# A change to a kernel

A Trainium2 kernel in raw Bass. Each change is traced through the code before it is run; then its result is given, and at the end why.

## The inputs

From the reference program:

~~~python
D_MODEL = 1024
BATCH = 1
SEQ = 1024
DEPTH = 1
DEC_BATCH = 8
DEC_SEQ = 1
PAST_LEN = 1024
PAGE_SIZE = 128
M_HEADS = 4
M_DQK = 64
M_DV = 128
M_CHUNK = 64
GATE_CAP = 15.0
N_HEADS = 8
N_KV = 2
HEAD_DIM = 64
HPG = N_HEADS // N_KV
CMP_BLOCK = 32
SEL_BLOCK = 64
TOP_K = 16
WINDOW = 512
Q_BLOCK = 128
ROPE_DIM = HEAD_DIM // 4
ROPE_THETA = 500000.0
D_FF = ((8 * D_MODEL // 3 + 255) // 256) * 256
EPS = 1e-6
NEG = -1e30
MQK = M_HEADS * M_DQK
MV = M_HEADS * M_DV
NQ = N_HEADS * HEAD_DIM
NKV = N_KV * HEAD_DIM
SPLITS = (('mq', MQK), ('mk', MQK), ('mv', MV), ('mo', MV), ('mi', M_HEADS), ('mf', M_HEADS),
          ('nq', NQ), ('nkv', 6 * NKV), ('ng', 3 * N_HEADS), ('ga', D_MODEL), ('gb', D_MODEL))
D_IN = sum(n for _, n in SPLITS)
kernel_name = 'hybrid_mlstm_nsa_decode_step'
~~~

The reference program's inputs, by name, type and shape:

~~~text
x_prompt: float32 [1, 1024, 1024]
x_sample: float32 [8, 1, 1024]
c_prompt: float32 [1, 1024]
c_sample: float32 [8, 1024]
cache_cmp_kv: float32 [1, 80, 128, 2, 2, 64]
cache_slc_kv: float32 [1, 80, 128, 2, 2, 64]
cache_win_kv: float32 [1, 8, 512, 2, 2, 64]
state_mlstm_C: float32 [1, 8, 4, 64, 128]
state_mlstm_n: float32 [1, 8, 4, 64]
state_mlstm_m: float32 [1, 8, 4]
page_table: int32 [8, 8]
g_pre_mix: float32 [1, 1024]
g_post_mix: float32 [1, 1024]
g_pre_ffn: float32 [1, 1024]
g_post_ffn: float32 [1, 1024]
w_ada: float32 [1, 1024, 6144]
b_ada: float32 [1, 6144]
w_in: float32 [1, 1024, 4896]
b_in: float32 [1, 4896]
mlstm_norm_w: float32 [1, 512]
w_cmp_k: float32 [1, 32, 64]
w_cmp_v: float32 [1, 32, 64]
w_proj_a: float32 [1, 512, 1024]
w_proj_b: float32 [1, 512, 1024]
w_out: float32 [1, 1024, 1024]
w_up: float32 [1, 1024, 5632]
w_down: float32 [1, 2816, 1024]
~~~

## The kernel

This version passes the check below. Parts that the changes do not touch are left out, as marked.

~~~python
from contextlib import ExitStack
import itertools
import numpy as np
import concourse.bass as bass
from concourse import mybir
ALU = mybir.AluOpType
ACT = mybir.ActivationFunctionType
AX = mybir.AxisListType
F32 = mybir.dt.float32
FR = mybir.dt.float32r
I32 = mybir.dt.int32
P = 128
D = 1024
KD = D // P
# ... lines 15 to 27 left out
DFF = 2816
KF = DFF // P
EPS = 1e-6
# ... lines 31 to 33 left out
MIX = C_GA
B_KV, B_NG = C_KV - C_NQ, C_NG - C_NQ
PA = C_NQ // 4
BW = 261
# ... lines 38 to 44 left out
def constants():
# ... lines 46 to 72 left out
    at, n = {}, 0
    for k, v in parts.items():
        at[k] = (n, n + v.shape[1])
        n += v.shape[1]
    return np.concatenate([v.astype(np.float32) for v in parts.values()], axis=1), at
# ... lines 78 to 91 left out
def build(nc, t, outs):
    (y_prompt, y_sample, cmp_prompt, slc_prompt, win_prompt, C_prompt, n_prompt, m_prompt,
     cmp_sample, slc_sample, win_sample, C_sample, n_sample, m_sample) = outs
    with ExitStack() as ctx:
# ... lines 96 to 110 left out
        ss = sb("ss", [P, 9])
        rstd = sb("rstd", [P, 9])
# ... lines 113 to 115 left out
        for name, shape in (("xn", [P, 2, D]), ("hT", [P, KD, TOK]), ("arena", [P, ARENA])):
# ... lines 117 to 119 left out
        def fr(name, within, at, *shape):
            return nc.alloc_sbuf_tensor_at(name, [P, *shape], FR, offset=place[within] + 4 * at)
        def room(at, *shape, rows=P):
            n = int(np.prod(shape))
            assert at + n <= ARENA, (at, shape)
            v = arena[0:rows, at:at + n]
            if len(shape) == 2:
                v = v.rearrange("p (a b) -> p a b", a=shape[0])
            if len(shape) == 3:
                v = v.rearrange("p (a b c) -> p a b c", a=shape[0], b=shape[1])
            return v
        xin = room(0, NT, D)
        xs = room(NT * D, D, rows=NS)
        cin = room(NT * D + D, D, rows=9)
        vrows = room(NT * D + 2 * D, P, rows=96)
        wada = [room(NT * D + 2 * D + P + s * KD * 512, KD, 512) for s in range(3)]
# ... lines 136 to 155 left out
        at = NT * MIX + MIX
        yaT = room(at, MH, TOK)
        at += MH * TOK
        ybT = room(at, NH * HD // P, TOK)
        at_nsa = at + NH * HD // P * TOK
        def take(rows, *shape):
            nonlocal at
            v = room(at, *shape, rows=rows)
            at += int(np.prod(shape))
            return v
        at = NT * MIX + 2 * MIX + 2 * KD * BW
# ... lines 167 to 184 left out
        at = at_nsa
# ... lines 186 to 192 left out
        at = at_nsa + 3520
        wck, wcv = take(P, HD), take(P, HD)
        gah = take(P, MF)
        at_free = at
# ... lines 197 to 235 left out
        for x_, (j, k, e) in enumerate(items):
            mine = []
# ... lines 238 to 244 left out
            for x, blocks in enumerate(groups):
                b = (first + x) % 2
                mine.append((b, blocks, used[b]))
                used[b] += 1
            fills_T[x_] = (mine, tuple(used))
            if x_ + 2 < NI and items[x_ + 2][1] is None:
                fill_q(items[x_ + 2][0])
# ... lines 252 to 261 left out
        at = 21568
# ... lines 263 to 266 left out
        assert at <= NT * MIX, at
        SR = NS * NH
        at = at_nsa
# ... lines 270 to 277 left out
        assert at <= at_free - 2 * HD - MF, at
        at = at_free
# ... lines 280 to 285 left out
        assert at <= 37984, at
        at = 37984
# ... lines 288 to 292 left out
        ylo = room(37984, D, rows=NS)
        sT_, sC = room(8256, DQ, DV), room(6 * TOK, DQ, DV)
        x1_dram = nc.dram_tensor("x1", [SEQ, D], F32, kind="Internal").ap()
        x1s_dram = nc.dram_tensor("x1_samples", [NS, D], F32, kind="Internal").ap()
# ... lines 297 to 309 left out
        def chains_ahead(u):
            return 2 * u + gates_ahead(u)
        def mg_bank(c):
            return 6 + c % 2
        def mg_weights(load):
            return wmg[(load - 1) % 2] if load else wmg0
        def mg_landed(load):
            return s_wmg[1 - load % 2], sum(16 * (2 + len(gates_of(x))) for x in range(load % 2, load + 1, 2))
        aT = room(0, KF, TOK)
        groups3 = [(0, 1, 2), (3, 4, 5), (6, 7, 8)]
        KN = (KD, KF)
        slots = [[("arena", x) for x in (20544, 35936, 33888)], [("hT", s * 2048) for s in range(4)]]
        slots[1].append(("arena", 35808))
        rw_raw = [[room(x, D) for _, x in slots[0]],
                  [hT[:, :, :].rearrange("p a b -> p (a b)")[:, x:x + D] for _, x in slots[1][:4]] + [room(slots[1][4][1], D)]]
# ... lines 325 to 330 stand in the diff
        xr = [[room((12352, 29600)[r] + j * D, D) for j in range(3)] for r in range(2)]
        Gp = [room((15424, 32672)[r], D) for r in range(2)]
        Gsm = [room((16448, 33696)[r], D, rows=NS) for r in range(2)]
        diag = [room((17472, 34720)[r], D) for r in range(2)]
        junk = room(17472, D)
        h_hi, h_lo = fr("h_hi", "hT", 0, KD, TOK), fr("h_lo", "arena", 25504, KD, TOK)
        hraw = [room(18496 + s * D, KD, P) for s in range(2)]
        hraw_s = room(24896, KD, NS)
        wup_at = (22704, 33760, 4 * TOK)
        wup = [room(x, 2 * KD, P) for x in wup_at]
        wup_lo = [fr(f"wup_lo{j}", "arena", x, 2 * KD, P) for j, x in enumerate(wup_at)]
        wup_hi = [fr("wup_hi0", "arena", 35808, 2 * KD, P), fr("wup_hi1", "xn", 0, 2 * KD, P), fr("wup_hi2", "arena", 6 * TOK, 2 * KD, P)]
        sil = [room(24960, TG), mnormB[:, 0:TG]]
        s_const, s_vrow, s_x = (sem(n) for n in ("const_c", "vrow_bmix", "x"))
        s_ada = [sem(f"ada{s}") for s in range(3)]
        s_ada_used = sem("ada_used")
        s_cT, s_vT, s_cS = sem("cT_ps"), sem("vT_ps"), sem("cT_silu")
        s_modps, s_mod, s_ss, s_ms, s_sd = (
            sem(n) for n in ("mod_ps", "mod", "ss", "meansq", "std"))
# ... lines 350 to 376 left out
        s_mgps, s_mgact, s_mgmul, s_mgdve = (sem(n) for n in ("merge_ps", "merge_sig", "merge_mul", "merge_dve"))
# ... lines 378 to 385 left out
        s_rhi, s_rlo, s_ra, s_rused = sem("rows_w_hi"), sem("rows_w_lo"), sem("rows_a"), sem("rows_used")
        s_yps, s_ytsq, s_ytdve, s_out, s_ss2, s_ylo = (
# ... lines 388 to 396 left out
        LAST = (8, 6, 7)
        def turn(rnd, n):
            return 9 * rnd + (6 + LAST.index(n) if rnd and n >= 6 else n) + 1
        def freed(eng, rnd, step):
            g, k = divmod(step, KN[rnd])
            if k < KN[rnd] - 1:
                eng.wait_ge(s_rused, (0, 3 * (KN[0] - 1))[rnd] + g * (KN[rnd] - 1) + k + 1)
            else:
                eng.wait_ge(s_yps, 9 * rnd + 3 * (g + 1))
        def rw_at(rnd, step):
            return 4 if rnd and step == 0 else step % RW[rnd]
        def rw_count(rnd, step):
            s = step % RW[rnd]
            before = len(range(s, 3 * KN[0], RW[0])) if rnd and s < RW[0] else 0
            return s_rw[s], 16 * (before + step // RW[rnd] + 1)
# ... lines 412 to 445 left out
        def _(sp):
# ... lines 447 to 622 left out
            load_keys(7)
            load_merge(5)
            for b in range(4):
                load_values(b)
            load_merge(6)
            load_merge(7)
            for b in range(4, NS):
                load_values(b)
            sp.wait_ge(s_newwin, 16)
            sp.wait_ge(s_rows, 16 * 10)
            w_out = t["w_out"][0].rearrange("(k p) n -> p k n", p=P)
            w_up = t["w_up"][0].rearrange("(k p) n -> p k n", p=P)
            w_down = t["w_down"][0].rearrange("(k p) n -> p k n", p=P)
            def load_rows(rnd, step):
                w = (w_out, w_down)[rnd]
# ... lines 638 to 647 stand in the diff
                else:
                    x, dst = (t["x_sample"][:, 0, :], x1s_dram)[rnd], xr[rnd][n % 3][0:NS, :]
                sp.dma_start(dst, x).then_inc(s_xr[n % 3], 16)
            def store(rnd, n):
                if rnd == 0:
                    sp.wait_ge(s_out, n + 1)
                    dst, src = (x1_dram[n * P:(n + 1) * P, :], yt[0][n % 4]) if n < NT else (x1s_dram, yt[0][n % 4][0:NS, :])
                    sp.dma_start(dst, src).then_inc(s_stored[n % 3], 16)
                else:
                    sp.wait_ge(s_out, turn(1, n))
                    dst, src = ((y_prompt[0, n * P:(n + 1) * P, :], xr[1][n % 3]) if n < NT
                                else (y_sample[:, 0, :], xr[1][n % 3][0:NS, :]))
                    sp.dma_start(dst, src).then_inc(s_stored[n % 3], 16)
            def load_up(col, s, place):
                sp.dma_start(wup[place][:, 0:8, :], w_up[:, :, bass.ds(col, P)]).then_inc(s_wl[s], 16)
# ... lines 663 to 665 left out
            sp.wait_ge(s_yb, 1)
            for step in range(3):
                load_rows(0, step)
            for load in range(10, 16):
                load_merge(load)
            sp.wait_ge(*mg_done(15))
            for n in groups3[0]:
                load_x(0, n)
            for g in range(3):
                for k in range(KD):
                    step = g * KD + k
                    if step >= 3:
                        load_rows(0, step)
                    if step == 3 * KD - 1:
                        sp.wait_ge(s_ra, 3 * KD)
# ... lines 681 to 687 stand in the diff
            sp.wait_ge(s_hsplit, 9)
            load_up(P, 1, 1)
            with sp.Fori(1, KF // 2) as i:
                for s in range(2):
                    sp.wait_ge(s_upps, i * 6 + (3 * s - 3))
                    load_up(i * 2 * P + s * P, s, s)
            sp.wait_ge(s_upps, 3 * KF - 3)
            load_rows(1, 0)
            sp.wait_ge(s_upps, 3 * KF)
            for step in range(1, 5):
                load_rows(1, step)
            for j in range(3):
                sp.wait_ge(s_stored[j], 16 * 3)
            for n in groups3[0]:
                load_x(1, n)
            for g in range(3):
                for k in range(KF):
                    step = g * KF + k
                    if step >= 5:
                        load_rows(1, step)
                    if g and 4 <= k < 7:
                        store(1, groups3[g - 1][k - 4])
                    if g and 7 <= k < 10:
                        n = groups3[g][k - 7]
                        sp.wait_ge(s_stored[n % 3], 16 * (3 + n // 3))
                        load_x(1, n)
            for n in LAST:
# ... lines 715 to 718 left out
        def _(pool):
# ... lines 720 to 762 left out
            for lo, heads in ((C_NQ, NH), (C_KV, NKV), (C_KV + 256, NKV), (C_KV + 512, NKV)):
# ... lines 764 to 771 left out
                nc.gpsimd.tensor_tensor(x1, tmp[0], tmp[1], ALU.subtract)
# ... lines 773 to 790 left out
            def split_a(rnd, step):
# ... lines 792 to 796 left out
                if rnd == 0 and g == 0:
                    pool.wait_ge(s_mgdve, 2 * k + 2)
# ... lines 799 to 801 left out
                if rnd == 1 and step < 3:
                    pool.wait_ge(s_upps, 3 * KF if step == 2 else 3 * KF - 3)
                    pool.wait_ge(s_updve, 3 * KF + 2 if step == 2 else 8)
                if step >= 3:
                    freed(pool, rnd, step - 3)
# ... lines 807 to 810 left out
                if g == 2:
                    nc.gpsimd.tensor_tensor(hi[:, 288:296], src[:, k, SEQ:TOK], hi[:, 256:264], ALU.subtract)
                    n, cols = 256, slice(768, SEQ)
                nc.gpsimd.tensor_tensor(lo[:, 0:n], src[:, k, cols], hi[:, 0:n], ALU.subtract).then_inc(s_ra, 1)
            def split_h(n):
# ... lines 816 to 824 left out
                nc.gpsimd.tensor_tensor(h_lo[:, :, cols], raw, h_hi[:, :, cols], ALU.subtract).then_inc(s_hsplit, 1)
            for g in range(3):
                for k in range(KD):
                    split_a(0, g * KD + k)
                    if g and k == 5:
                        split_h(groups3[g - 1][0])
                    if g and k == 7:
                        split_h(groups3[g - 1][1])
# ... lines 833 to 837 left out
            for step in range(3 * KF):
                split_a(1, step)
        @block.scalar
        def _(act):
# ... lines 842 to 845 left out
            def x_sq(n):
# ... lines 847 to 850 left out
                nc.scalar.activation(xn[0:r, n % 2, :], x, ACT.Square, accum_out=ss[0:r, n:n + 1]).then_inc(s_ss, 1)
                act.wait_ge(s_ms, n + 1)
                nc.scalar.activation(rstd[:, n:n + 1], rstd[:, n:n + 1], ACT.Sqrt).then_inc(s_sd, 1)
# ... lines 854 to 875 left out
            with act.Fori(0, NT // 2) as i:
                for s in range(2):
                    act.wait_ge(s_qkps, i * 4 + (2 * s + 1))
                    act.wait_ge(s_st, i * 2 + (s + 1))
                    nc.scalar.activation(qT[s], ps[0:DQK, 0, :].rearrange("p (h t) -> p h t", h=MH), ACT.Copy, scale=DQK ** -0.5)\
# ... lines 881 to 884 left out
                    nc.scalar.activation(qeT[s], ps[0:DQK, 0, :].rearrange("p (h t) -> p h t", h=MH), ACT.Copy, scale=DQK ** -0.5)\
# ... lines 886 to 891 left out
            nc.scalar.activation(hn, hn, ACT.Sqrt).then_inc(s_hsd, 1)
# ... lines 893 to 899 left out
            for c in range(NT):
                act.wait_ge(s_yT, c + 1)
                nc.scalar.activation(yaT[:, :, c * P:(c + 1) * P], ps[:, YTB[c % 4], :].rearrange("p (h t) -> p h t", h=MH), ACT.Copy)\
# ... lines 903 to 921 left out
            def att_out(j, i):
                act.wait_ge(s_pv, pv_before(j, 2 * i + 1) + 1)
                nc.scalar.activation(ybT[:, j, i * P:(i + 1) * P], ps[:, 6, 0:P], ACT.Copy).then_inc(s_comb, 1)
            def scaled_q(out, src):
                return nc.scalar.activation(out, src, ACT.Copy, scale=HD ** -0.5)
# ... lines 927 to 942 left out
            def samples_act(n):
# ... lines 944 to 951 left out
                if 3 <= n <= 18 and n % 2:
# ... lines 953 to 956 left out
                    nc.scalar.activation(pT[:, 0:512], ps[:, 4, :], ACT.Copy).then_inc(s_pga, 1)
                if 3 <= n <= 18 and n % 2 == 0:
                    b = (n - 4) // 2
                    act.wait_ge(s_pgps, 2 * b + 2)
                    nc.scalar.activation(wT, ps[:, 4, :], ACT.Copy).then_inc(s_pga, 1)
                if n == 6:
                    act.wait_ge(s_sh2, 1)
                    nc.scalar.activation(hg[:, 9:10], hg[:, 9:10], ACT.Sqrt).then_inc(s_shd, 1)
                if n == 19:
                    for turn, x, j in ((1, Scm, 0), (2, Swn, 2)):
                        act.wait_ge(s_softm, turn)
                        nc.scalar.activation(x, x, ACT.Exp, bias=small[:, j:j + 1], accum_out=small[:, 4 + j:5 + j]).then_inc(s_softe, 1)
                if n == 22:
                    act.wait_ge(s_softm, 3)
                    nc.scalar.activation(Ssl, Ssl, ACT.Exp, bias=small[:, 1:2], accum_out=small[:, 5:6]).then_inc(s_softe, 1)
                if n == 24:
                    act.wait_ge(s_sPT, 1)
# ... lines 974 to 980 stand in the diff
                    act.wait_ge(s_mgps, c + 1)
                    if u:
                        act.wait_ge(s_mgdve, u)
                    nc.scalar.activation(sgm[j], ps[:, mg_bank(c), 0:TG], ACT.Sigmoid,
                                         bias=vecT[:, 48 + 8 * j + m:49 + 8 * j + m]).then_inc(s_mgact, 1)
                samples_act(2 * u + 1)
                samples_act(2 * u + 2)
                if 18 <= u < 21:
                    rows_hi(0, u - 18)
            def rows_sq(rnd, n):
                r, b = (P if n < NT else NS), 2 * (n % 3)
                act.wait_ge(*((s_yps, turn(rnd, n)) if n < NT else (s_ylo, rnd + 1)))
                if n >= 4:
                    if rnd == 0:
                        for j in ((n - 4,) if n < 6 else range(3)):
                            act.wait_ge(s_stored[j], 16 * (n // 3))
                        act.wait_ge(s_xn2, n - 3)
                    else:
                        act.wait_ge(s_out, 9 + n - 3)
                nc.scalar.activation(yt[rnd][n % 4][0:r, :], ps[0:r, b:b + 2, :].rearrange("p b c -> p (b c)"), ACT.Square,
                                     accum_out=ss[0:r, n:n + 1]).then_inc(s_ytsq, 1)
            def rows_sqrt(count, g):
                act.wait_ge(s_ms, 8 + count)
                nc.scalar.activation(rstd[:, 3 * g:3 * g + 3], rstd[:, 3 * g:3 * g + 3], ACT.Sqrt).then_inc(s_sd, 1)
            def x1_sq(n):
                r = P if n < NT else NS
                act.wait_ge(s_out, n + 1)
                if n:
                    act.wait_ge(s_ss2, n)
                nc.scalar.activation(junk[0:r, :], yt[0][n % 4][0:r, :], ACT.Square, accum_out=ss[0:r, n:n + 1]).then_inc(s_ss2, 1)
            def h2_act(n):
                b = 4 if n == 7 else 6
                act.wait_ge(s_hT, n + 1)
                if n >= 2:
                    act.wait_ge(s_hsplit, n - 1)
                for k in range(KD // 2):
# ... lines 1017 to 1022 stand in the diff
            for g in range(3):
                for k in range(KD):
                    step = g * KD + k
                    if step >= 3:
                        rows_hi(0, step)
# ... lines 1028 to 1033 stand in the diff
                        rows_sqrt(2 + 2 * (g - 1), g - 1)
                    if k == 2:
                        x1_sq(mine[0])
                    if k == 3:
                        x1_sq(mine[1])
                        x1_sq(mine[2])
                        rows_sqrt(3 + 2 * (g - 1), g - 1)
                    if k >= 5:
                        h2_act(mine[k - 5])
            def w_hi(s, count, place):
                act.wait_ge(s_wl[s], count)
                nc.scalar.activation(wup_hi[place][:, :, :], wup[place], ACT.Copy).then_inc(s_whi, 1)
            def silu(u, count):
# ... lines 1047 to 1061 stand in the diff
                    for q in range(3):
                        u = s * 3 + q
                        if q == 2 and not (last and s):
                            w_hi(1 - s, i * 32 + (32 + 32 * s), 1 - s)
                        silu(u, i * 6 + u)
                        if last and u == 3:
                            rows_hi(1, 0)
            up_act(0)
            with act.Fori(1, KF // 2 - 1) as i:
                up_act(i)
            up_act(KF // 2 - 1, last=True)
            for g in range(3):
                for k in range(KF):
                    if g or k:
                        rows_hi(1, g * KF + k)
# ... lines 1077 to 1086 stand in the diff
            own = Tally(s_dve)
            def step(ins):
                ins.then_inc(s_dve, 1)
                own.n += 1
                dve.wait_ge(s_dve, own.value())
            nc.vector.memset(ss[:, :], 1.0).then_inc(s_ss, 1)
            dve.wait_ge(s_vT, 1)
            step(nc.vector.tensor_copy(vecT[:, :], ps[:, 6, 0:96]))
            def ada_take(c):
                dve.wait_ge(s_ada_used, c + 1)
                if c >= 2:
                    dve.wait_ge(s_modps, c - 1)
                nc.vector.tensor_copy(mod_row(c), ps[:, ada_banks(c)[0], :]).then_inc(s_modrow, 1)
            def mod_take(lo, hi):
                at = (lo - NC1) * 36 if lo >= NC1 else 0
                dve.wait_ge(s_modps, hi)
                return nc.vector.tensor_tensor(modT[:, 4 * lo:4 * hi, :],
                                               ps[:, ada_banks(lo)[1], at:at + 36 * (hi - lo)].rearrange("p (m c) -> p m c", c=9),
# ... lines 1105 to 1107 left out
            def prep(n):
                x, r = (xin[:, n, :], P) if n < NT else (xs, NS)
                dve.wait_ge(s_ss, n + 2)
                nc.vector.tensor_scalar(rstd[:, n:n + 1], ss[:, n:n + 1], 1.0 / D, EPS, ALU.mult, ALU.add).then_inc(s_ms, 1)
                dve.wait_ge(s_sd, n + 1)
                step(nc.vector.reciprocal(rstd[:, n:n + 1], rstd[:, n:n + 1]))
                if n >= 2:
                    dve.wait_ge(s_xT, n - 1)
                nc.vector.tensor_scalar(xn[0:r, n % 2, :], x, rstd[0:r, n:n + 1], None, ALU.mult).then_inc(s_xn, 1)
# ... lines 1117 to 1140 left out
            def take_mix(n, bank, cols):
# ... lines 1142 to 1145 left out
                elif n == NT:
# ... lines 1147 to 1170 left out
            taken = itertools.count()
# ... lines 1172 to 1176 left out
            def rope(rows, pm, lead, which):
                for lo, heads in which:
# ... lines 1179 to 1196 left out
                    nc.vector.tensor_tensor(x1, tmp[0], tmp[1], ALU.subtract)
# ... lines 1198 to 1210 left out
            nc.vector.scalar_tensor_tensor(lf, lf, 0.0, gtmp, ALU.min, ALU.subtract).then_inc(s_gate, 1)
# ... lines 1212 to 1217 left out
            step(nc.vector.tensor_tensor(aR, iR, bR, ALU.subtract))
# ... lines 1219 to 1229 left out
            nc.vector.tensor_tensor(row[:, 5, :], row[:, 3, :], row[:, 4, :], ALU.subtract).then_inc(s_rowsb, 1)
# ... lines 1231 to 1235 left out
            nc.vector.tensor_tensor(emR, bR, nmxR, ALU.subtract).then_inc(s_bR, 1)
# ... lines 1237 to 1260 left out
            def m_back(c):
# ... lines 1262 to 1271 left out
                step(nc.vector.reciprocal(dn, dn))
# ... lines 1273 to 1300 left out
            nc.vector.tensor_scalar(hn, hn, 1.0 / DV, EPS, ALU.mult, ALU.add).then_inc(s_h, 1)
# ... lines 1302 to 1308 left out
            step(nc.vector.reciprocal(hn, hn))
# ... lines 1310 to 1354 left out
            def cmp_scale(t):
# ... lines 1356 to 1360 left out
                step(nc.vector.reciprocal(flat, flat))
# ... lines 1362 to 1364 left out
            def att_rec(t):
# ... lines 1366 to 1370 left out
                nc.vector.reciprocal(rec[:, u % 4:u % 4 + 1], rsum[:, u % 4:u % 4 + 1]).then_inc(s_rec, 1)
# ... lines 1372 to 1385 left out
            def samples_dve(n):
                if n == 0:
                    dve.wait_ge(s_smp, 16 * 33)
                    for x in (sg, hg):
                        step(nc.vector.tensor_tensor(x[:, 6:7], x[:, 1:2], x[:, 2:3], ALU.add))
                        step(nc.vector.tensor_tensor(x[:, 3:4], x[:, 6:7], x[:, 0:1], ALU.max))
                        nc.vector.tensor_tensor(x[:, 4:5], x[:, 0:1], x[:, 3:4], ALU.subtract)
                        step(nc.vector.tensor_tensor(x[:, 5:6], x[:, 6:7], x[:, 3:4], ALU.subtract))
# ... lines 1394 to 1437 left out
                if n == 6:
# ... lines 1439 to 1444 left out
                    step(nc.vector.reciprocal(hg[:, 8:9], hg[:, 8:9]))
# ... lines 1446 to 1448 left out
                    nc.vector.tensor_scalar(hg[:, 9:10], hg[:, 9:10], 1.0 / DV, EPS, ALU.mult, ALU.add).then_inc(s_sh2, 1)
                if n == 8:
                    dve.wait_ge(s_shd, 2)
                    step(nc.vector.reciprocal(hg[:, 9:10], hg[:, 9:10]))
# ... lines 1453 to 1468 left out
                if n == 20:
                    dve.wait_ge(s_softe, 1)
                    step(nc.vector.reciprocal(small[:, 8:9], small[:, 4:5]))
# ... lines 1472 to 1486 left out
                if n == 23:
                    dve.wait_ge(s_softe, 3)
                    step(nc.vector.reciprocal(small[:, 4:7], small[:, 4:7]))
                    step(nc.vector.tensor_tensor(small[:, 4:7], small[:, 4:7], sgt, ALU.mult))
                    for j, x in ((0, Scm), (1, Ssl), (2, Swn)):
                        ins = nc.vector.tensor_scalar(x, x, small[:, 4 + j:5 + j], None, ALU.mult)
                    step(ins)
                    dve.sem_inc(s_soft, 1)
                if n == 24:
                    dve.wait_ge(s_sPT, 1)
                    nc.vector.tensor_copy(PTw[:, 0:256], ps[:, 5, 0:256])
                    nc.vector.tensor_copy(PTw[0:NCMP, 256:320], ps[0:NCMP, 5, 256:320])
                    nc.vector.tensor_copy(PTw[0:NS, 320:448], ps[0:NS, 5, 320:448]).then_inc(s_sPTe, 1)
                if n == 32:
                    dve.wait_ge(s_sps, SP_O)
                    for h in range(NH):
                        g, odd = h // HPG, h % 2
                        ins = nc.vector.tensor_copy(ybT[odd * HD:(odd + 1) * HD, h // 2, SEQ:TOK],
                                                    ps[g * HD:(g + 1) * HD, 0, h:SR:NH])
                    ins.then_inc(s_yb, 1)
# ... lines 1507 to 1513 stand in the diff
                ins.then_inc(s_diag, 1)
            def G_copy(rnd, samples):
                dve.wait_ge(s_Gps, 2 * rnd + 1 + samples)
                if samples:
                    src, dst = ps[0:NS, GB[rnd]:GB[rnd] + 2, :], Gsm[rnd]
                else:
                    src, dst = ps[:, GB[rnd]:GB[rnd] + 2, :], Gp[rnd]
                step(nc.vector.tensor_copy(dst, src.rearrange("p b c -> p (b c)")))
                dve.sem_inc(s_Gsb, 1)
            samples_dve(0)
            for u, (m, q, load) in enumerate(mg_units):
                samples_dve(2 * u + 1)
                mg, ready = merT[:, m, q * TG:(q + 1) * TG], 0 not in gates_of(load)
                for j in range(2):
                    c = chains_ahead(u + 1) - 2 + j
                    dve.wait_ge(s_mgps, c + 1)
                    if ready and j == 0:
                        if u:
                            dve.wait_ge(s_mgdve, u)
# ... lines 1533 to 1541 left out
                if ready:
                    nc.vector.scalar_tensor_tensor(mg, sgm[0], 0.5, sgm[1], ALU.mult, ALU.add).then_inc(s_mgdve, 1)
                else:
                    nc.vector.tensor_tensor(mg, sgm[0], sgm[1], ALU.add).then_inc(s_mgdve, 1)
# ... lines 1546 to 1565 left out
            def mean_sq(g):
                nc.vector.tensor_scalar(rstd[:, 3 * g:3 * g + 3], ss[:, 3 * g:3 * g + 3], 1.0 / D, EPS, ALU.mult, ALU.add).then_inc(s_ms, 1)
            def inverse(count, g):
                dve.wait_ge(s_sd, 8 + count)
                step(nc.vector.reciprocal(rstd[:, 3 * g:3 * g + 3], rstd[:, 3 * g:3 * g + 3]))
            def add_x(rnd, n):
                r = P if n < NT else NS
                dve.wait_ge(s_xr[n % 3], 16 * (3 * rnd + n // 3 + 2))
                dve.wait_ge(s_ytdve, turn(rnd, n))
                x, y = xr[rnd][n % 3][0:r, :], yt[rnd][n % 4][0:r, :]
                nc.vector.scalar_tensor_tensor(x if rnd else y, y, rstd[0:r, n:n + 1], x, ALU.mult, ALU.add)\
                  .then_inc(s_out, 1)
            def norm_x1(n):
                r = P if n < NT else NS
                if n >= 2:
                    dve.wait_ge(s_hT, n - 1)
                nc.vector.tensor_scalar(xn[0:r, n % 2, :], yt[0][n % 4][0:r, :], rstd[0:r, n:n + 1], None, ALU.mult).then_inc(s_xn2, 1)
# ... lines 1583 to 1591 left out
            def second_norm(g):
                dve.wait_ge(s_ss2, 3 * g + 3)
                mean_sq(g)
                inverse(3 + 2 * g, g)
            dve.wait_ge(*mg_done(15))
            for g in range(3):
                for k in range(KD):
                    at_step = g * KD + k
                    if at_step >= 3:
                        if g and k == 2:
                            add_x(0, groups3[g - 1][0])
# ... lines 1603 to 1605 left out
                    mine = groups3[g - 1]
                    if k == 0:
                        for n in mine:
                            take_y(0, n)
                        mean_sq(g - 1)
                        inverse(2 + 2 * (g - 1), g - 1)
                    if k == 2:
                        add_x(0, mine[1])
                        add_x(0, mine[2])
                    if k == 3:
                        second_norm(g - 1)
                        norm_x1(mine[0])
                        norm_x1(mine[1])
                    if k == 5:
                        h2_dve(mine[0])
                        norm_x1(mine[2])
                    if k > 5:
                        h2_dve(mine[k - 5])
            def w_lo(place, count):
# ... lines 1625 to 1643 stand in the diff
            nc.vector.tensor_tensor(h_lo[:, :, 7 * P:8 * P], hraw[1], h_hi[:, :, 7 * P:8 * P], ALU.subtract).then_inc(s_hsplit, 1)
            dve.wait_ge(s_sT, 2)
            step(nc.vector.tensor_tensor(hraw_s, ps[:, 6, 0:64].rearrange("p (k c) -> p k c", c=NS), sc2[:, :, 1:9], ALU.mult))
            nc.vector.tensor_tensor(hraw_s, hraw_s, modT[:, 24:32, 1:9], ALU.add).then_inc(s_sh, 1)
            dve.sem_inc(s_updve, 2)
            def up_dve(i, last=False):
                for s in range(2):
                    for q in range(3):
                        u = s * 3 + q
                        if q == 2 and not (last and s):
                            w_lo(1 - s, i * 2 + (s + 2))
                        dve.wait_ge(s_upact, i * 6 + (u + 1))
                        nc.vector.tensor_tensor(aT[:, bass.ds(i * 2 + s, 1), q * TG:(q + 1) * TG].rearrange("p a c -> p (a c)"),
                                                sil[u % 2], ps[:, 2 * q + 1, 0:TG], ALU.mult).then_inc(s_updve, 1)
                        if last and u == 3:
# ... lines 1659 to 1662 left out
            with dve.Fori(1, KF // 2 - 1) as i:
                up_dve(i)
            up_dve(KF // 2 - 1, last=True)
            dve.wait_ge(s_upps, 3 * KF)
            for g in range(3):
                for k in range(KF):
                    if g and k == 2:
                        add_x(1, groups3[g - 1][0])
                    if g or k:
                        rows_lo(1, g * KF + k)
                    if g == 0:
                        if k == 1:
                            G_diag(1, gg2)
                        if k == 5:
                            G_copy(1, 0)
                        if k == 9:
                            G_copy(1, 1)
                        continue
                    if k == 1:
# ... lines 1682 to 1688 stand in the diff
            low_y(1)
            for x_, n in enumerate(LAST):
# ... lines 1691 to 1697 stand in the diff
        def _(pe):
            pe.wait_ge(s_const, 80)
            for k in range(KD):
                ins = nc.tensor.transpose(ps[:, 7, k * 9:(k + 1) * 9], cin[:, k * P:(k + 1) * P], ident[0:9, 0:9])
            ins.then_inc(s_cT, 1)
            pe.wait_ge(s_vrow, 96)
            nc.tensor.transpose(ps[:, 6, 0:96], vrows, ident[0:96, 0:96]).then_inc(s_vT, 1)
            pe.wait_ge(s_cS, 1)
            def ada(c):
                w, landed, count = ada_chunk(c)
                pe.wait_ge(landed, count)
                if c > NC1:
                    pe.wait_ge(s_modrow, c)
                for k in range(KD):
                    j = k % 4
# ... lines 1713 to 1715 left out
            def mod(c):
                pe.wait_ge(s_modrow, c + 1)
                for i in range(4):
                    at = (4 * (c - NC1 if c >= NC1 else c) + i) * 9
                    ins = nc.tensor.matmul(ps[:, ada_banks(c)[1], at:at + 9], mod_row(c)[:, i * P:(i + 1) * P], cst("pick")[:, 0:9],
# ... lines 1721 to 1780 left out
            mixed = itertools.count()
# ... lines 1782 to 2129 left out
            def rows_tile(rnd, step, n):
                g, k = divmod(step, KN[rnd])
                j, a, w = n % 3, step % 3, rw_at(rnd, step)
                first, last = k == 0, k == KN[rnd] - 1
                for half in range(2):
                    cols = slice(half * 512, (half + 1) * 512)
                    if n < NT:
                        rows, out = slice(j * P, (j + 1) * P), ps[:, 2 * j + half, :]
                        nc.tensor.matmul(out, ra_hi[rnd][a][:, rows], rw_hi[rnd][w][:, cols], start=first, stop=False)
                        nc.tensor.matmul(out, ra_lo[rnd][a][:, rows], rw_hi[rnd][w][:, cols], start=False, stop=False)
                        ins = nc.tensor.matmul(out, ra_hi[rnd][a][:, rows], rw_lo[rnd][w][:, cols], start=False, stop=last)
                    else:
                        out = ps[0:40, 4 + half, :]
                        nc.tensor.matmul(out, ra_hi[rnd][a][:, 256:296], rw_hi[rnd][w][:, cols], start=first, stop=False)
                        ins = nc.tensor.matmul(out, ra_hi[rnd][a][:, 256:296], rw_lo[rnd][w][:, cols], start=False, stop=last)
# ... lines 2145 to 2147 left out
            def rows_step(rnd, step):
                g, k = divmod(step, KN[rnd])
                pe.wait_ge(s_ra, (0, 3 * KD)[rnd] + step + 1)
                pe.wait_ge(s_rlo, (0, 3 * KD)[rnd] + step + 1)
                for n in groups3[g]:
                    if k == 0 and g:
                        pe.wait_ge(s_ytdve, 9 * rnd + n - 2)
                    if rnd and step == 0 and n == 2:
                        pe.wait_ge(s_updve, 3 * KF + 2)
                    ins = rows_tile(rnd, step, n)
                if k < KN[rnd] - 1:
                    ins.then_inc(s_rused, 1)
            def h2_transpose(n):
                pe.wait_ge(s_xn2, n + 1)
                if 0 < n < 7:
                    pe.wait_ge(s_hTa, n)
                    pe.wait_ge(s_hTd, n)
                b = 4 if n == 7 else 6
                for k in range(KD):
                    ins = nc.tensor.transpose(ps[:, b + k // 4, (k % 4) * P:(k % 4 + 1) * P], xn[:, n % 2, k * P:(k + 1) * P], ident)
                ins.then_inc(s_hT, 1)
            pe.wait_ge(s_Gsb, 2)
            for g in range(3):
                for k in range(KD - 2):
                    rows_step(0, g * KD + k)
                    if g == 1 and k == 0:
# ... lines 2174 to 2183 stand in the diff
            def chain3(bank, place, k0, q):
                for k in range(KD):
                    toks = slice(q * TG, (q + 1) * TG)
                    for j, (w, h) in enumerate(((wup_hi[place], h_hi), (wup_hi[place], h_lo), (wup_lo[place], h_hi))):
                        ins = nc.tensor.matmul(ps[:, bank, 0:TG], w[:, k0 + k, :], h[:, k, toks],
                                               start=(k == 0 and j == 0), stop=(k == KD - 1 and j == 2))
                return ins
            def up_unit(place, q):
                chain3(2 * q, place, 0, q)
                chain3(2 * q + 1, place, 8, q).then_inc(s_upps, 1)
            pe.wait_ge(s_wlo, 1)
            pe.wait_ge(s_ytdve, 7)
            pe.wait_ge(s_hsplit, 3)
            up_unit(2, 0)
            h2_transpose(6)
# ... lines 2199 to 2205 left out
            for k in range(KD):
                ins = nc.tensor.transpose(ps[:, 6, k * NS:(k + 1) * NS], xn[0:NS, 0, k * P:(k + 1) * P], ident[0:NS, 0:NS])
            ins.then_inc(s_sT, 1)
            pe.wait_ge(s_hTa, 8)
            pe.wait_ge(s_hsplit, 9)
            up_unit(2, 2)
            for f in range(1, KF):
                pe.wait_ge(s_wlo, f + 1)
                for q in range(3):
                    pe.wait_ge(s_updve, 3 * f + q + 1)
                    up_unit(f % 2, q)
            pe.wait_ge(s_updve, 3 * KF + 1)
            for step in range(3 * KF - 3):
                rows_step(1, step)
                if step == 2:
# ... lines 2221 to 2230 stand in the diff
        "g_post_ffn", "w_ada", "b_ada", "w_in", "b_in", "mlstm_norm_w", "w_cmp_k", "w_cmp_v", "w_proj_a", "w_proj_b",
        "w_out", "w_up", "w_down"]
_KV = (2, NKV, HD)
_OUTS = [(1, SEQ, D), (NS, 1, D), (1, 1, SEQ) + _KV, (1, 1, SEQ) + _KV, (1, 1, WIN) + _KV,
         (1, 1, MH, DQK, DV), (1, 1, MH, DQK), (1, 1, MH),
         (1, NS, 1) + _KV, (1, NS, 1) + _KV, (1, NS, WIN) + _KV,
         (1, NS, MH, DQK, DV), (1, NS, MH, DQK), (1, NS, MH)]
def kernel(**inputs):
    import concourse.bacc as _bacc
    from concourse.bass_utils import run_bass_kernel_spmd as _run
    nc = _bacc.Bacc("TRN2", target_bir_lowering=False, num_devices=1)
    arrays, args = {}, {}
    for name in _INS + ["const"]:
        a = CONST if name == "const" else np.ascontiguousarray(inputs[name])
        arrays[f"in_{name}"] = a
# ... lines 2246 to 2250 left out
~~~

## The check

Each version is built for the chip and then run in the instruction-level simulator with its race detector on. The run must end, and the outputs must be finite and agree with the reference within bounds. A version can fail by a data race, a semaphore race, a deadlock, NaN or inf, wrong values, a read of memory that it has not written, or a refusal by the build. The simulator fills memory that was never written with NaN and refuses most reads of bytes that still belong to an earlier tile.

## Change 1, to the kernel above

~~~diff
--- before.py
+++ after.py
@@ -325,6 +325,10 @@
         rw_lo = [[fr(f"rw_lo{r}{j}", w, x, D) for j, (w, x) in enumerate(slots[r])] for r in range(2)]
         rw_hi = [[fr(f"rw_hi{r}{j}", w, x + D, D) for j, (w, x) in enumerate(slots[r])] for r in range(2)]
         RW = (3, 4)
+        EARLY = (KD + 1, 2 * KD + 1)
+        rw_early = room(37984, D)
+        def rw_from(rnd, step):
+            return rw_early if rnd == 0 and step in EARLY else rw_raw[rnd][rw_at(rnd, step)]
         ra_hi = [[fr(f"ra_hi{r}{j}", "arena", (22592, 22704)[r] + j * 768, 384) for j in range(3)] for r in range(2)]
         ra_lo = [[fr(f"ra_lo{r}{j}", "arena", (22592, 22704)[r] + j * 768 + 384, 384) for j in range(3)] for r in range(2)]
         yt = [[room((8256, 25504)[r] + j * D, D) for j in range(4)] for r in range(2)]
@@ -638,10 +642,16 @@
                 k = step % KN[rnd]
                 if rnd and step == RW[rnd]:
                     sp.wait_ge(s_rhi, 3 * KD + 1)
+                elif rnd == 0 and step == EARLY[0]:
+                    sp.wait_ge(s_mgdve, 24)
+                    sp.wait_ge(s_rhi, step - RW[0] + 1)
+                elif rnd == 0 and step == EARLY[1]:
+                    sp.wait_ge(s_rlo, EARLY[0] + 1)
+                    sp.wait_ge(s_rhi, step - RW[0] + 1)
                 elif step >= RW[rnd]:
                     freed(sp, rnd, step - RW[rnd])
                 sem_, count = rw_count(rnd, step)
-                sp.dma_start(rw_raw[rnd][rw_at(rnd, step)], w[:, k, :]).then_inc(sem_, 16)
+                sp.dma_start(rw_from(rnd, step), w[:, k, :]).then_inc(sem_, 16)
             def load_x(rnd, n):
                 if n < NT:
                     x, dst = (t["x_prompt"][0], x1_dram)[rnd][n * P:(n + 1) * P, :], xr[rnd][n % 3]
@@ -681,7 +691,8 @@
                         load_up(0, 0, 2)
                     if g and 3 <= k < 6:
                         store(0, groups3[g - 1][k - 3])
-                        load_x(0, groups3[g][k - 3])
+                    if g and k >= 5:
+                        load_x(0, groups3[g][k - 5])
             for n in groups3[2]:
                 store(0, n)
             sp.wait_ge(s_yps, 9)
@@ -974,7 +985,9 @@
                     nc.scalar.activation(PTs[:, 0, :], ps[:, 4, :], ACT.Copy).then_inc(s_sPTe, 1)
             def rows_hi(rnd, step):
                 act.wait_ge(*rw_count(rnd, step))
-                nc.scalar.activation(rw_hi[rnd][rw_at(rnd, step)][:, :], rw_raw[rnd][rw_at(rnd, step)], ACT.Copy).then_inc(s_rhi, 1)
+                if rnd == 0 and step in EARLY:
+                    freed(act, rnd, step - RW[rnd])
+                nc.scalar.activation(rw_hi[rnd][rw_at(rnd, step)][:, :], rw_from(rnd, step), ACT.Copy).then_inc(s_rhi, 1)
             samples_act(0)
             for u, (m, q, load) in enumerate(mg_units):
                 for c, j in enumerate(gates_of(load), chains_ahead(u)):
@@ -1017,6 +1030,7 @@
                     ins = nc.scalar.activation(hraw[n % 2][:, k, :], ps[:, b, k * P:(k + 1) * P], ACT.Identity,
                                                scale=sc2[:, k, 0:1], bias=modT[:, 24 + k, 0:1])
                 ins.then_inc(s_hTa, 1)
+            def h2_hi(n):
                 act.wait_ge(s_hTa, n + 1)
                 act.wait_ge(s_hTd, n + 1)
                 nc.scalar.activation(h_hi[:, :, n * P:(n + 1) * P], hraw[n % 2], ACT.Copy).then_inc(s_act, 1)
@@ -1028,6 +1042,10 @@
                     if g == 0:
                         continue
                     mine = groups3[g - 1]
+                    if k >= 6:
+                        h2_hi(mine[k - 6])
+                    if k == 0 and g == 2:
+                        h2_hi(2)
                     if k == 0:
                         for n in mine:
                             rows_sq(0, n)
@@ -1047,15 +1065,27 @@
                 act.wait_ge(s_upps, count + 1)
                 act.wait_ge(s_updve, count + 1)
                 nc.scalar.activation(sil[u % 2], ps[:, 2 * (u % 3), 0:TG], ACT.Silu).then_inc(s_upact, 1)
+            h2_hi(5)
             w_hi(0, 32, 2)
-            for n in groups3[2]:
-                rows_sq(0, n)
-            rows_sqrt(6, 2)
-            for n in groups3[2]:
-                x1_sq(n)
-            rows_sqrt(7, 2)
+            def tile_sqrt(n, count):
+                act.wait_ge(s_ms, 8 + count)
+                nc.scalar.activation(rstd[:, n:n + 1], rstd[:, n:n + 1], ACT.Sqrt).then_inc(s_sd, 1)
+            rows_sq(0, 6)
+            tile_sqrt(6, 6)
+            rows_sq(0, 7)
+            x1_sq(6)
+            tile_sqrt(7, 7)
+            tile_sqrt(6, 8)
+            x1_sq(7)
+            rows_sq(0, 8)
+            tile_sqrt(7, 9)
+            tile_sqrt(8, 10)
+            x1_sq(8)
             h2_act(6)
+            h2_hi(6)
+            tile_sqrt(8, 11)
             h2_act(7)
+            h2_hi(7)
             act.wait_ge(s_sT, 2)
             def up_act(i, first=False, last=False):
                 for s in range(2):
@@ -1077,10 +1107,10 @@
                     if g and k == 1:
                         for n in groups3[g - 1]:
                             rows_sq(1, n)
-                        rows_sqrt(8 + g - 1, g - 1)
+                        rows_sqrt(12 + g - 1, g - 1)
             for x_, n in enumerate(LAST):
                 rows_sq(1, n)
-                act.wait_ge(s_ms, 18 + x_)
+                act.wait_ge(s_ms, 22 + x_)
                 nc.scalar.activation(rstd[:, n:n + 1], rstd[:, n:n + 1], ACT.Sqrt).then_inc(s_sd, 1)
         @block.vector
         def _(dve):
@@ -1507,7 +1537,7 @@
             def rows_lo(rnd, step):
                 dve.wait_ge(s_rhi, (0, 3 * KD)[rnd] + step + 1)
                 at = rw_at(rnd, step)
-                nc.vector.tensor_tensor(rw_lo[rnd][at][:, :], rw_raw[rnd][at], rw_hi[rnd][at][:, :], ALU.subtract).then_inc(s_rlo, 1)
+                nc.vector.tensor_tensor(rw_lo[rnd][at][:, :], rw_from(rnd, step), rw_hi[rnd][at][:, :], ALU.subtract).then_inc(s_rlo, 1)
             def G_diag(rnd, gg):
                 for k in range(KD):
                     ins = nc.vector.tensor_scalar(diag[rnd][:, k * P:(k + 1) * P], ident, gg[:, k, 0:1], None, ALU.mult)
@@ -1625,19 +1655,29 @@
                 dve.wait_ge(s_whi, count)
                 nc.vector.tensor_tensor(wup_lo[place][:, :, :], wup[place], wup_hi[place][:, :, :], ALU.subtract).then_inc(s_wlo, 1)
             w_lo(2, 1)
-            mine = groups3[2]
+            def tile_norm(n, count):
+                nc.vector.tensor_scalar(rstd[:, n:n + 1], ss[:, n:n + 1], 1.0 / D, EPS, ALU.mult, ALU.add).then_inc(s_ms, 1)
+                dve.wait_ge(s_sd, 8 + count)
+                step(nc.vector.reciprocal(rstd[:, n:n + 1], rstd[:, n:n + 1]))
             take_y(0, 6)
+            tile_norm(6, 6)
+            add_x(0, 6)
             take_y(0, 7)
+            tile_norm(7, 7)
+            add_x(0, 7)
+            dve.wait_ge(s_ss2, 7)
+            tile_norm(6, 8)
+            norm_x1(6)
             low_y(0)
+            dve.wait_ge(s_ss2, 8)
+            tile_norm(7, 9)
+            norm_x1(7)
             take_y(0, 8)
-            mean_sq(2)
-            inverse(6, 2)
-            for n in mine:
-                add_x(0, n)
-            second_norm(2)
-            norm_x1(6)
-            norm_x1(7)
+            tile_norm(8, 10)
+            add_x(0, 8)
             h2_dve(6)
+            dve.wait_ge(s_ss2, 9)
+            tile_norm(8, 11)
             norm_x1(8)
             h2_dve(7)
             dve.wait_ge(s_act, 8)
@@ -1682,7 +1722,7 @@
                         for n in groups3[g - 1]:
                             take_y(1, n)
                         mean_sq(g - 1)
-                        inverse(8 + g - 1, g - 1)
+                        inverse(12 + g - 1, g - 1)
                     if k == 2:
                         add_x(1, groups3[g - 1][1])
                         add_x(1, groups3[g - 1][2])
@@ -1691,7 +1731,7 @@
                 dve.wait_ge(s_ytsq, turn(1, n))
                 nc.vector.tensor_scalar(rstd[:, n:n + 1], ss[:, n:n + 1], 1.0 / D, EPS, ALU.mult, ALU.add).then_inc(s_ms, 1)
                 take_y(1, n)
-                dve.wait_ge(s_sd, 18 + x_)
+                dve.wait_ge(s_sd, 22 + x_)
                 step(nc.vector.reciprocal(rstd[:, n:n + 1], rstd[:, n:n + 1]))
                 add_x(1, n)
         @block.tensor
@@ -2174,10 +2214,11 @@
                         pe.wait_ge(s_mgdve, 24)
                     if g and 3 <= k < 6:
                         h2_transpose(groups3[g - 1][k - 3])
-                pe.wait_ge(s_ra, (g + 1) * KD)
-                pe.wait_ge(s_rlo, (g + 1) * KD)
                 for n in groups3[g]:
                     for step in range((g + 1) * KD - 2, (g + 1) * KD):
+                        if n == groups3[g][0]:
+                            pe.wait_ge(s_ra, step + 1)
+                            pe.wait_ge(s_rlo, step + 1)
                         ins = rows_tile(0, step, n)
                         if n == groups3[g][-1] and step == (g + 1) * KD - 2:
                             ins.then_inc(s_rused, 1)
@@ -2221,10 +2262,11 @@
                     G_rows(1)
                 if step == 6:
                     G_samples(1, gg2)
-            pe.wait_ge(s_ra, 3 * KD + 3 * KF)
-            pe.wait_ge(s_rlo, 3 * KD + 3 * KF)
             for n in LAST:
                 for step in range(3 * KF - 3, 3 * KF):
+                    if n == LAST[0]:
+                        pe.wait_ge(s_ra, 3 * KD + step + 1)
+                        pe.wait_ge(s_rlo, 3 * KD + step + 1)
                     rows_tile(1, step, n)
 _INS = ["x_prompt", "x_sample", "c_prompt", "c_sample", "cache_cmp_kv", "cache_slc_kv", "cache_win_kv",
         "state_mlstm_C", "state_mlstm_n", "state_mlstm_m", "page_table", "g_pre_mix", "g_post_mix", "g_pre_ffn",
~~~

### Trace

1. Diff, in order.
 - `rw_early = room(37984, D)` is added for round-0 steps `EARLY = (9, 17)`.
 - SP `load_rows` gets other waits for 9 and 17, and its destination becomes `rw_from`.
 - `load_x(0, ...)` moves from k=3..5 to k=5..7.
 - ACT `rows_hi` gains `freed(act, ...)` on early steps.
 - `h2_act` is split. Its second half, the `h_hi` copy with `s_act`, becomes `h2_hi`, issued later.
 - The ACT and DVE tail for tiles 6, 7 and 8 goes from grouped to per tile (`s_ms`, `s_sd`, `s_out`, `s_ss2`, `s_xn2`).
 - Round-1 counts rise by 4.
 - `rows_lo` reads `rw_from`.
 - PE tail waits become per step, in both rounds.

2. Is `rw_early` in bounds and legal? It spans 37984..39008, the columns `ylo` already takes, so `room`'s assertion covers it. The highest round-0 slot is 35936+2048 = 37984, so they only touch. It is F32 SBUF, read by ACT and DVE.

3. Who else uses those columns? `ylo` is first written by `low_y(0)`, after DVE's `rows_lo(0,17)`. That one waited for `rows_hi(0,17)`, so both readers precede it. Older tenants come from left-out lines, among them those after `at = 37984`. SP waits `s_mgdve, 24`, the last of 24 merge units. DVE reaches it after `samples_dve(32)`, which itself waits for PE's `SP_O`. Merge and sample temporaries are behind that wait; the tenants cannot be named.

4. Step 9 by numbers. SP waits `s_rhi >= 7`, so ACT has passed `rows_hi(0,6)` and the previous load on `s_rw[0]` (value 48) has landed. Step 9 raises it to 64, and `rw_count` gives 16*(3+1)=64. No two DMAs share the semaphore in flight. ACT's `freed(act,0,6)` waits `s_rused >= 7`. PE gives six increments for k=0..5, and the tail gives the seventh on the last tile of step 6. `rw_hi[0]` is therefore free. DVE writes `rw_lo[0]` only after `s_rhi >= 10`, so it inherits the release.

5. Step 17: `s_rlo >= 10` means DVE finished reading step 9's early buffer, and ACT read it before that. `s_rhi >= 15` covers step 14's load on `s_rw[2]`. ACT's `freed` of step 14 waits 7+6+1=14, which PE provides. Step 12 later loads slot 0 after `freed(9)`, `s_rused >= 9`. That closes the staging buffer.

6. `load_x`: can tile 3's load overwrite data in use? At g=1, k=5 SP has passed `store(0,0..2)`, which wait `s_out` 1, 2, 3, so `xr` is read out. At g=2 the three stores wait 4, 5, 6. `add_x(0,3)` comes at DVE g=2, k=2, long after issue. Tile 8 loads at step 23 with only `s_ra 24` ahead of it.

7. `h2_hi` delays: is there a cycle with Pool? Pool at g=1, k=5 runs `split_a(13)`, then `split_h(0)` needs the `h_hi` copy. ACT issues it at k=6 after `rows_hi(14)`, whose load needs PE step 11. PE step 11 needs only `split_a(11)`. `h2_dve(0)` is at DVE k=5. No cycle. `h2_act(2)` waits `s_hsplit >= 1`, and `h2_hi(0)` was issued before it. Pool's `split_h(1)` gets `h2_hi(1)` at k=7. At g=2, `h2_hi(2)` precedes `rows_sq(0,3)`. `h2_act(4)` needs split 2, already released. `h2_hi(5)` runs before `w_hi`, and `s_act` still counts 8 tiles.

8. Tail counts. After two groups `s_ms` is 9+4=13. DVE order is (6,6),(7,7),(6,8),(7,9),(8,10),(8,11), giving 14..19. ACT's `tile_sqrt` order is the same, with waits 14..19. Round 1: `8+12`=20, 21, then 22+x. All agree.

9. Tail liveness.
 - ACT: rows_sq 6, sqrt, rows_sq 7, x1_sq 6 (needs `s_out` 7), sqrt 15, sqrt 16, x1_sq 7 (`s_out` 8), rows_sq 8 (`s_ylo` 1), sqrt 17, 18, x1_sq 8, h2_act 6, h2_hi 6, sqrt 19.
 - DVE gives `s_out` 7 before asking for `s_sd` 15, and `s_out` 8 before 16. It runs `low_y(0)` before `tile_norm(7,9)`.
 - `h2_hi(6)` needs `s_hTd` 7 from `h2_dve(6)`, which precedes `tile_norm(8,11)`.
 - PE's transpose 6 needs `s_xn2` 7 from `norm_x1(6)`. No cycle appears.

10. `rstd[:,6]` is rewritten by `tile_norm(6,8)` after `add_x(0,6)` read it. `dve.wait_ge(s_ss2, 7)` follows `x1_sq(6)`, which waited `s_out` 7, so the read is complete. Tiles 7 and 8 use 8 and 9 alike. `ss[:,6]` is rewritten by `x1_sq(6)` only after the first norm's round trip through `s_ms` and `s_sd`.

11. `xn` and `yt` slots: `norm_x1(6)` waits `s_hT` 5, `norm_x1(7)` waits 6, `norm_x1(8)` waits 7. Each covers its predecessor in that half. `rows_sq(0,8)` waits `s_xn2` 5 and the second stores before reusing `yt[0][0]`.

12. PSUM in the tail. Tile 8 occupies banks 4 and 5 until `take_y(0,8)`; `h2_transpose(7)` writes banks 4 and 5. Formerly `norm_x1(7)` came after `take_y(0,8)`, so `s_xn2 >= 8` implied the evacuation. Now `norm_x1(7)` is before it, and that implication is gone. Does PE wait `s_ytdve` 9 explicitly? The deciding lines, between `h2_transpose(6)` and the sample transposes, are left out. The printed neighbour `pe.wait_ge(s_ytdve, 7)` before `up_unit(2, 0)` shows PE guarding bank reuse by `s_ytdve` explicitly. Banks 2 and 3 for the next unit remain implied, since `norm_x1(6)` follows `take_y(0,7)`. This stays open and is not a proven fault.

13. PE step waits: for g=0 the first tile waits `s_ra`, `s_rlo` 7 then 8; later tiles inherit them. Round 1 waits 24+64..24+66 on tile 8, first in `LAST`. Pool's producers depend on steps three earlier, already issued. These close.

14. Weighing: staging, counts, liveness and SBUF reuse all close. The riskiest new access is `h2_transpose(7)` into banks 4 and 5 against tile 8's evacuation, resting on an unseen PE wait. For the early buffer the closing lines are `sp.wait_ge(s_mgdve, 24)` and `sp.wait_ge(s_rlo, EARLY[0] + 1)`; `freed(act, rnd, step - RW[rnd])` closes the slot. The forecast is a pass, with a data race as the main alternative.

Verdict before the run: it passes the check (chance of passing: 70 in 100).

### Result

The version passed the check. It also gave the right result on a Trainium2 chip.

## Why change 1 passed

A near version failed with a semaphore race:

~~~text
SemaphoreRace: SP (I-2334) increments semaphore 213:rows_w0 from 48 to 64 and is not ordered after Activation (I-4737)'s wait for it >= 48, which can be met by SP (I-2328) (incremented it to 48) and also by this update: on hardware the wait may pass after either.
~~~

From that version to this one:

~~~diff
--- before.py
+++ after.py
@@ -645,6 +645,8 @@
                 elif rnd == 0 and step == EARLY[0]:
                     sp.wait_ge(s_mgdve, 24)
+                    sp.wait_ge(s_rhi, step - RW[0] + 1)
                 elif rnd == 0 and step == EARLY[1]:
                     sp.wait_ge(s_rlo, EARLY[0] + 1)
+                    sp.wait_ge(s_rhi, step - RW[0] + 1)
                 elif step >= RW[rnd]:
                     freed(sp, rnd, step - RW[rnd])
~~~

The easiest place to break is the early load of steps 9 and 17. Both skip `freed(sp, rnd, step - RW[rnd])`, because their data goes to `rw_early` rather than the slot still in use. That wait had also ordered the semaphore: PE's release of step 6 comes after ACT's conversion of step 6.

Steps 0, 3, 6 and 9 all count on `s_rw[0]`, to 16, 32, 48 and 64. In the near version step 9 waited only for `s_mgdve` 24. The message shows SP raising `rows_w0` from 48 to 64 with no order after an Activation wait for 48, which by `rw_count` is likely `rows_hi(0, 6)`. The rule is the message's: the wait may pass on either update. The Trainium skill's page on DMA bandwidth and descriptors gives the harm: engines finish independently, so a later DMA's early increments can fill an earlier count before its data has landed.

The added `sp.wait_ge(s_rhi, step - RW[0] + 1)` is `s_rhi >= 7` for step 9, so `rows_hi(0, 6)` is complete. For step 17 it is 15, covering step 14 on `s_rw[2]` (80, then 96). Slot safety moves to ACT's `freed`, and reuse of `rw_early` rests on `sp.wait_ge(s_rlo, EARLY[0] + 1)`.

The trace in hindsight. The forecast was right. Step 4 decided it: `s_rhi >= 7` places step 9's increments after ACT's wait for 48, exactly what the near version lacked; step 5 does the same for step 17.

Two steps say "only" falsely. In step 7, "PE step 11 needs only `split_a(11)`" leaves out that `rows_step` also waits `s_rlo >= 12`, DVE's `rows_lo(0, 11)`. The other is step 6, "with only `s_ra 24` ahead of it". `load_rows(0, 23)` also waits `s_rused >= 19` through `freed` of step 20, and the stores wait `s_out` up to 6.

Steps 3 and 12 rested on left-out lines. The pass shows that the checker found no conflict over `rw_early`'s older tenants, or between `take_y(0, 8)` and `h2_transpose(7)` on banks 4 and 5. It does not show which line orders them. The chip's right result is separate evidence for that run only.

To carry over. When a prefetch gets its own buffer and drops the wait for slot release, check that its DMA semaphore increments still come after the consumer's wait for the previous load on that same semaphore, or after the increments which that wait counts.
